# A change to a kernel

A Trainium2 kernel in Tile. Each change is traced through the code before it is run; then its result is given, and at the end why.

## The inputs

From the reference program:

~~~python
D_MODEL = 1024
BATCH = 1
SEQ = 512
DEPTH = 2
BLOCK = 128
RET_HEADS = 4
RET_DIM = 128
SB_HEADS = 8
SB_DIM = 64
DIFF_HEADS = 8
DIFF_DIM = 64
REL_BUCKETS = 32
REL_MAX_DIST = 128
D_FF = 2816
CONV_W = 3
ALPHA = (2 * DEPTH) ** 0.25
BETA = (8 * DEPTH) ** -0.25
LN_EPS = 1e-5
ROPE_BASE = 10000.0
RET_W = RET_HEADS * RET_DIM
SB_W = SB_HEADS * SB_DIM
EVEN_IN = 4 * RET_W + 3 * SB_W
EVEN_SPLITS = [RET_W, 2 * RET_W, 3 * RET_W, 4 * RET_W, 4 * RET_W + SB_W, 4 * RET_W + 2 * SB_W]
DIFF_W = DIFF_HEADS * 2 * DIFF_DIM
ODD_IN = 3 * DIFF_W
N_EVEN = (DEPTH + 1) // 2
N_ODD = DEPTH // 2
DEPTH_2 = 1
MEM_LEN = 256
EPS = 1e-6
SSD_INNER = 2 * D_MODEL
SSD_HEAD_DIM = 64
SSD_HEADS = SSD_INNER // SSD_HEAD_DIM
SSD_GROUPS = 4
SSD_HPG = SSD_HEADS // SSD_GROUPS
SSD_STATE = 128
SSD_CONV = 5
SSD_CHUNK = 128
SSD_XBC = SSD_INNER + 2 * SSD_GROUPS * SSD_STATE
ATTN_HEAD_DIM = 64
ATTN_Q_HEADS = D_MODEL // ATTN_HEAD_DIM
ATTN_KV_HEADS = 4
ATTN_WINDOW = 128
ATTN_BLOCK = 128
def setup_inputs(seed=0):
    out = dict(first_inputs(seed))
    for name, value in second_inputs(seed + 1).items():
        if name != "x":
            out[name + "_2"] = value
    return out
def setup_inputs(seed=0):
    import zlib
    import numpy as np
    out = dict(_drawn_inputs(seed))
    spreads = {}
    factors = {'lam_q1': 8.0,
     'lam_q2': 2.918,
     'lam_k2': 4.496,
     'subln_g': 8.0,
     'conv_b': 4.76,
     'norm_mix_g_2': 3.53,
     'conv_b_2': 3.3,
     'ssd_norm_g_2': 5.574,
     'attn_sink_2': 64.0,
     'norm_xattn_g_2': 8.0,
     'norm_mem_g_2': 8.0,
     'norm_ffn_g_2': 4.266,
     'norm_final_g_2': 8.058,
     'd_skip_2': 8.0}
    for name, (base, spread) in spreads.items():
        noise = np.random.default_rng([zlib.crc32(name.encode()), seed]).standard_normal(out[name].shape)
        drawn = base * np.exp(spread * noise) if base else spread * noise
        out[name] = __import__('jax').numpy.asarray(drawn.astype(out[name].dtype))
    for name, factor in factors.items():
        out[name] = (out[name] * factor).astype(out[name].dtype)
    return out
~~~

## The kernel

This version passes the check below. Parts that the changes do not touch are left out, as marked.

~~~python
import math
from contextlib import ExitStack
import numpy as np
import concourse.bass as bass
import concourse.tile as tile
from concourse import mybir
from concourse._compat import with_exitstack
F32 = mybir.dt.float32
F32R = mybir.dt.float32r
AF = mybir.ActivationFunctionType
ALU = mybir.AluOpType
AX = mybir.AxisListType
PSUM = bass.MemoryType.PSUM
DRAM = bass.MemoryType.DRAM
P = 128
S = 512
NT = 4
D = 1024
DFF = 2816
KF = DFF // P
MEM = 256
NEG = -1.0e30
ALPHA = (2 * 2) ** 0.25
LN_EPS = 1e-5
RMS_EPS = 1e-6
LAM_INIT = 0.8 - 0.6 * math.exp(-0.3 * 1)
EXP_SET = "natural_log_exp_and_others"
Z0, XS0, B0, C0, DT0, Q0, KV0, GS0, GA0 = 0, 2048, 4096, 4608, 5120, 5184, 6208, 6720, 7744
LAT = {"rms": 3.0, "ln": 4.5, "lnrms": 7.5}
PASS = 0.216
def _layout(parts):
    at, out = 0, {}
    for name, n in parts:
        out[name] = (at, n)
        at += n
    return out, at
_CL, _CN = _layout(
    [
        ("ident", P),
        ("le", P),
        ("ge", P),
        ("onehot", 640),
        ("rows", 4),
        ("delta", 16),
        ("rope", NT * 64),
        ("half", 1),
    ]
)
def _t5_bucket(rel):
    n = np.maximum(rel, 0)
    nf = np.maximum(n, 1).astype(np.float32)
    large = 16 + (
        np.log(nf / np.float32(16)) / np.float32(math.log(128 / 16)) * np.float32(16)
    ).astype(np.int32)
    return np.where(n < 16, n, np.minimum(large, 31))
def _constants():
    c = np.zeros((P, _CN), np.float32)
    def put(name, a):
        at, n = _CL[name]
        c[: a.shape[0], at : at + n] = a
    i = np.arange(P)
    put("ident", np.eye(P, dtype=np.float32))
    le = (i[:, None] <= i[None, :]).astype(np.float32)
    put("le", le)
    put("ge", le.T)
    rel = 511 - np.arange(640)
    oh = np.zeros((33, 640), np.float32)
    oh[_t5_bucket(rel), np.arange(640)] = 1.0
    oh[:, rel < 0] = 0.0
    oh[32, rel < 0] = NEG
    put("onehot", oh)
    gi, kind, head = (i // 32) % 2, (i // 8) % 4, i % 8
    rows = np.zeros((P, 4), np.float32)
    for k in range(4):
        rows[:, k] = kind == k
    put("rows", rows)
    put("delta", ((gi * 8 + head)[:, None] == np.arange(16)[None]).astype(np.float32))
    t = np.arange(S, dtype=np.float32)
    inv = (np.float32(10000.0) ** (-np.arange(32, dtype=np.float32) / np.float32(32))).astype(np.float32)
    ang = (t[:, None] * inv[None]).astype(np.float32)
    rope = np.stack([np.cos(ang), np.sin(ang)], 1).astype(np.float32)
    put("rope", rope.reshape(NT, P, 64).transpose(1, 0, 2).reshape(P, NT * 64))
    put("half", np.full((P, 1), -0.5, np.float32))
    inv = (np.float32(10000.0) ** (-np.arange(0, 128, 2, dtype=np.float32) / np.float32(128))).astype(np.float32)
    ang = (t[:, None] * inv[None]).astype(np.float32)
    lg = np.log(1.0 - 2.0 ** (-5.0 - np.arange(4, dtype=np.float64)))
    qd = np.exp(lg[None] * (np.arange(S)[:, None] - 256.0))
    kd = np.exp(lg[None] * (256.0 - np.arange(S)[:, None])) * 128.0**-0.5
    cs = np.stack([np.cos(ang), np.sin(ang)], 1).astype(np.float64)
    ret = np.stack([cs[:, :, None] * qd[:, None, :, None], cs[:, :, None] * kd[:, None, :, None]], 1)
    k = np.arange(64)
    sel = np.zeros((64, 2, P), np.float32)
    for b in range(2):
        src = (i // 64) * 32 + (2 * b + gi) * 8 + head
        sel[:, b] = k[:, None] == src[None]
    return c, ret.astype(np.float32).reshape(S, 2 * 2 * 4 * 64), sel.reshape(64, 2 * P)
class Net:
    def __init__(self, ctx, tc, t):
        self.tc, self.nc, self.t = tc, tc.nc, t
        nc = self.nc
        pool = lambda name, bufs, **k: ctx.enter_context(tc.tile_pool(name=name, bufs=bufs, **k))
        self.cp = pool("cp", 1)
        self.wr = pool("wr", 2)
        self.wp = pool("wp", 4)
        self.t4p = pool("t4p", 4)
        self.sm = pool("sm", 4)
        self.mmp = pool("mmp", 4, space=PSUM)
        self.n = 0
        self.c = self.cp.tile([P, _CN], F32, name="consts")
        nc.scalar.dma_start(self.c[:, :P], t["consts"][:, :P])
        self.ident = self.con("ident")
        self.x = self.cp.tile([P, NT, D], F32, name="x")
        self.xh = self.cp.tile([P, 8, S], F32R, name="xh")
        self.xl = self.cp.tile([P, 8, S], F32R, name="xl")
        names = ("norm_mix_g_2", "norm_xattn_g_2", "norm_mem_g_2", "norm_ffn_g_2")
        self.gains = self.cp.tile([P, 4, 8], F32, name="gains")
        self.gain_of = {n: i for i, n in enumerate(names)}
        self.lanes = []
        self.ready = 0
        self.asked, self.raws, self.split_q, self.taken = [], [], [], 0
        self.loaded = 0
    def start(self):
        nc, t = self.nc, self.t
        for i in range(NT):
            if i == 2:
                self._load()
                self._load()
            nc.sync.dma_start(self.x[:, i], t["x"][0, i * P : (i + 1) * P])
        nc.scalar.dma_start(self.c[:, P:], t["consts"][:, P:])
        rows = self.t4((8, 4, P))
        for n, i in self.gain_of.items():
            nc.scalar.dma_start(rows[:, i], t[n][0].rearrange("(f p) -> f p", p=P))
        for i in range(NT):
            self.to_x(self.x[:, i], i, self.mmt)
            yield 0.9
        ps = self.mmt((P, 4, 8))
        for i in range(4):
            nc.tensor.transpose(ps[:, i], rows[:, i], self.ident[:8, :8])
        nc.vector.tensor_copy(self.gains, ps)
        yield 0.1
    def con(self, name, parts=P):
        at, n = _CL[name]
        return self.c[:parts, at : at + n]
    def nm(self, base):
        self.n += 1
        return f"{base}_{self.n}"
    def mmt(self, shape=(P, S)):
        return self.mmp.tile(list(shape), F32, tag="mm", name=self.nm("mm"))
    def t4(self, shape=(P, D), dt=F32):
        return self.t4p.tile(list(shape), dt, tag="t4", name=self.nm("t4"))
    def small(self, n, parts=P):
        tag, bufs = ("s8", 28) if n <= 8 else ("s24", 6)
        return self.sm.tile([parts, n], F32, tag=tag, bufs=bufs, name=self.nm("sm"))
    def run(self, main):
        now, main_at, cond = 0.0, 0.0, None
        main_live = True
        while True:
            pick = None
            for lane in self.lanes:
                if not lane["q"]:
                    continue
                if lane["cond"] is not None and lane["cond"]():
                    lane["cond"] = None
                if lane["cond"] is None and lane["at"] <= now:
                    pick = lane
                    break
            if pick is None and main_live:
                if cond is not None and cond():
                    cond = None
                if cond is None and main_at <= now:
                    pick = "main"
            if pick is None:
                waits = [l["at"] for l in self.lanes if l["q"] and l["cond"] is None]
                if main_live and cond is None:
                    waits.append(main_at)
                if not waits:
                    assert not main_live and not any(l["q"] for l in self.lanes), "stuck"
                    return
                now = max(now, min(waits))
                continue
            gen = main if pick == "main" else pick["q"][0]
            try:
                v = next(gen)
            except StopIteration:
                if pick == "main":
                    main_live = False
                else:
                    pick["q"].pop(0)
                continue
            if callable(v):
                if pick == "main":
                    cond = v
                else:
                    pick["cond"] = v
            elif v >= 0:
                now += v
            elif pick == "main":
                main_at = now - v
            else:
                pick["at"] = now - v
    def lane(self):
        lane = {"q": [], "at": 0.0, "cond": None}
        self.lanes.append(lane)
        return lane
    def ask_cols(self, w, c0, n=2):
        wide = int(P * n)
        each = min(wide, P)
        src = w[:, c0 : c0 + wide].rearrange("(k p) c -> p k c", p=P)
        cuts = [(slice(None), slice(None), slice(i, i + each)) for i in range(0, wide, each)]
        self.asked.append((src, [P, 8, wide], cuts, (8, each)))
    def ask_rows(self, w, k0, nk, c0):
        src = w[k0 * P : (k0 + nk) * P, c0 : c0 + S].rearrange("(k p) c -> p k c", p=P)
        self.asked.append((src, [P, nk, S], [(slice(None), slice(2 * i, 2 * i + 2)) for i in range(nk // 2)], (2, S)))
    def ask_toks(self, w, c0):
        self.ask_rows(w, 0, 4, c0)
        self.ask_rows(w, 4, 4, c0)
    def _load(self):
        src, shape, cuts, form = self.asked[self.loaded]
        raw = self.wr.tile(shape, F32, tag="wraw", name=self.nm("wraw"))
        self.nc.sync.dma_start(raw, src)
        self.raws.extend((raw[c], form) for c in cuts)
        self.loaded += 1
    def _split(self):
        nc = self.nc
        raw, (a, b) = self.raws.pop(0)
        hi = self.wp.tile([P, a * b], F32R, tag="whi", name=self.nm("whi"))
        lo = self.wp.tile([P, a * b], F32R, tag="wlo", name=self.nm("wlo"))
        v = lambda x: x.rearrange("p (a b) -> p a b", a=a)
        nc.scalar.activation(v(hi), raw, AF.Copy)
        nc.vector.tensor_tensor(v(lo), raw, v(hi.bitcast(F32)), ALU.subtract)
        self.split_q.append((v(hi), v(lo)))
    def take(self, n=1, ahead=2):
        while len(self.split_q) < n + ahead:
            while len(self.raws) < 4 and self.loaded < len(self.asked):
                self._load()
            if not self.raws:
                break
            self._split()
        while len(self.raws) < 3 and self.loaded < len(self.asked):
            self._load()
        out, self.split_q = self.split_q[:n], self.split_q[n:]
        assert len(out) == n
        return out
    def mm3(self, out, ah, al, bh, bl, first, last):
        mm = self.nc.tensor.matmul
        mm(out, al, bh, start=first, stop=False)
        mm(out, ah, bl, start=False, stop=False)
        mm(out, ah, bh, start=False, stop=last)
    def evac2(self, ps, hi, lo):
        self.nc.scalar.activation(hi, ps, AF.Copy)
        self.nc.vector.tensor_tensor(lo, ps, hi.bitcast(F32), ALU.subtract)
    def feat(self, piece, xs=None, cols=slice(0, S), ps=None, n=S):
        hi, lo = piece
        if xs is None:
            xs = [(self.xh[:, k], self.xl[:, k]) for k in range(8)]
        ps = self.mmt((P, n)) if ps is None else ps
        for k, (h, l) in enumerate(xs):
            self.mm3(ps[:, cols], hi[:, k], lo[:, k], h[:, cols], l[:, cols], k == 0, k == 7)
        return ps
    def feats_by_half(self, n):
        pieces = self.take(n)
        out = [self.mmt() for _ in range(n)]
        for h in range(2):
            yield lambda: self.ready >= 2 * h + 2
            for p, ps in zip(pieces, out):
                self.feat(p, cols=slice(256 * h, 256 * h + 256), ps=ps)
                yield 12 * PASS
        return out
    def toks(self, evac, nt=NT, xs=None, wait=False, hold=None):
        xh, xl = (self.xh, self.xl) if xs is None else xs
# ... lines 271 to 283 left out
    def bcast(self, vec):
        g = self.t4()
        self.nc.scalar.dma_start(g, vec.partition_broadcast(P))
        return g
    def rsqrt(self, out, in_, scale, eps):
        nc = self.nc
        n = in_.shape[-1]
        v = self.small(n)
        nc.vector.tensor_scalar(v, in_, scale, eps, ALU.mult, ALU.add)
        nc.gpsimd.tensor_tensor(out, v, self.con("half").to_broadcast([P, n]), ALU.pow)
    def to_feat(self, src, t, xh, xl, ps_tile, gain=None):
        nc = self.nc
        ts = slice(t * P, (t + 1) * P)
        for h in range(2):
            ps = ps_tile((P, 4, P))
            ks = slice(4 * h, 4 * h + 4)
            for k in range(4):
# ... lines 301 to 305 left out
            for k in range(4):
# ... lines 307 to 309 left out
                nc.vector.scalar_tensor_tensor(xl[:, f, ts], ps[:, k], g, xh[:, f, ts].bitcast(F32), ALU.mult, ALU.subtract)
    def to_x(self, src, t, ps_tile, gain=None):
        assert self.ready == t
        self.to_feat(src, t, self.xh, self.xl, ps_tile, gain)
        self.ready = t + 1
    def ask_out(self, w, order):
        groups = [order[i : i + 2] for i in range(0, len(order), 2)]
        for h in range(2):
            for g in groups:
                if len(g) == 2 and g[1] == g[0] + 1:
                    self.ask_rows(w, 2 * g[0], 4, h * S)
                else:
                    for a in g:
                        self.ask_rows(w, 2 * a, 2, h * S)
    def out_proj(self, y, order, scale, norm, tail=2, conds=None):
        nc, tc = self.nc, self.tc
        self.ready = 0
        def mms(acc, t, a, piece):
            hi, lo = piece
            ts = slice(t * P, (t + 1) * P)
            for j in range(2):
                yh, yl = y[2 * a + j]
                self.mm3(
                    acc, yh[:, ts], yl[:, ts], hi[:, j], lo[:, j],
                    a == order[0] and j == 0, a == order[-1] and j == 1,
                )
        def add(acc, t, h):
            xt = self.x[:, t, h * S : (h + 1) * S]
            if scale == 1.0:
                nc.vector.tensor_tensor(xt, acc, xt, ALU.add)
            else:
                nc.vector.scalar_tensor_tensor(xt, xt, scale, acc, ALU.mult, ALU.add)
            norm.half(t, h)
        with tc.tile_pool(name=self.nm("accp"), bufs=4, space=PSUM, reuse_waits="tile") as accp:
            acct = lambda shape=(P, S): accp.tile(list(shape), F32, tag="acc", name=self.nm("acc"))
# ... lines 345 to 371 left out
class LayerNorm:
    def __init__(self, net, g, b, out=None):
        self.net, self.g, self.b, self.out = net, g, b, out
        self.st = {}
        self.done = 0
    def load(self):
        self.gt, self.bt = self.net.bcast(self.g), self.net.bcast(self.b)
    def half(self, t, h):
        net = self.net
        if h == 0:
            self.st[t] = net.small(12)
        net.nc.vector.bn_stats(self.st[t][:, 6 * h : 6 * h + 6], net.x[:, t, h * S : (h + 1) * S])
    def apply(self, t):
        net, nc = self.net, self.net.nc
        xt = net.x[:, t]
        mv = net.small(2)
        nc.vector.bn_aggr(mv, self.st[t])
        r = net.small(1)
        net.rsqrt(r, mv[:, 1:2], 1.0, LN_EPS)
        nc.vector.scalar_tensor_tensor(xt, xt, mv[:, 0:1], self.gt, ALU.subtract, ALU.mult)
        nc.vector.scalar_tensor_tensor(xt, xt, r, self.bt, ALU.mult, ALU.add)
    def finish(self, t, ps_tile):
        net, nc = self.net, self.net.nc
        xt = net.x[:, t]
        self.apply(t)
        if self.out is not None:
            nc.scalar.dma_start(self.out[0, t * P : (t + 1) * P], xt)
        yield -LAT["ln"]
        if self.out is None:
            net.to_x(xt, t, ps_tile)
        self.done += 1
        yield 0.9
class RmsNorm:
    def __init__(self, net, g, out=None, first=None):
        self.net, self.g, self.out, self.first = net, g, out, first
        self.st = {}
        self.done = 0
    def load(self):
        if self.first is not None:
            self.first.load()
        if self.out is not None:
            self.gt = self.net.bcast(self.net.t[self.g])
    def half(self, t, h):
        net = self.net
        if self.first is not None:
            self.first.half(t, h)
            return
        if h == 0:
            self.st[t] = net.small(2)
        junk = net.t4((P, S))
        net.nc.scalar.activation(junk, net.x[:, t, h * S : (h + 1) * S], AF.Square, accum_out=self.st[t][:, h : h + 1])
    def finish(self, t, ps_tile):
        net, nc = self.net, self.net.nc
        xt = net.x[:, t]
        h = net.t4()
        ss = net.small(1)
        if self.first is not None:
            self.first.apply(t)
            nc.scalar.activation(h, xt, AF.Square, accum_out=ss)
        else:
            nc.vector.tensor_tensor(ss, self.st[t][:, 0:1], self.st[t][:, 1:2], ALU.add)
        r2 = net.small(1)
        net.rsqrt(r2, ss, 1.0 / D, RMS_EPS)
        if self.out is not None:
            nc.vector.scalar_tensor_tensor(h, xt, r2, self.gt, ALU.mult, ALU.mult)
            nc.sync.dma_start(self.out[0, t * P : (t + 1) * P], h)
        else:
            nc.vector.tensor_scalar(h, xt, r2, None, ALU.mult)
        yield -LAT["rms"] if self.first is None else -LAT["lnrms"]
        if self.out is None:
            net.to_x(h, t, ps_tile, self.g)
        self.done += 1
        yield 0.9
class Raw:
    def __init__(self, net, out):
        self.net, self.out, self.done = net, out, 0
    def load(self):
        pass
    def half(self, t, h):
        pass
    def finish(self, t, ps_tile):
        self.net.nc.sync.dma_start(self.out[0, t * P : (t + 1) * P], self.net.x[:, t])
        self.done += 1
        yield 0.0
def load_cols(net, pool, name, dram, n, reps):
    nc = net.nc
    out = pool.tile([P, reps, n], F32, name=name)
    rows = net.t4((n, reps, P))
    nc.scalar.dma_start(rows, dram.rearrange("r (f p) -> f r p", p=P))
    ps = net.mmt((P, reps, n))
    for r in range(reps):
        nc.tensor.transpose(ps[:, r], rows[:, r], net.ident[:n, :n])
    nc.vector.tensor_copy(out, ps)
    return out
def ask_even(net):
    w_in, w_out = net.t["w_in_even"][0], net.t["w_out_even"][0]
    net.ask_cols(w_in, 4 * S, 1)
    net.ask_cols(w_in, 4 * S + P, 1)
    net.ask_cols(w_in, 5 * S)
    net.ask_toks(w_in, 3 * S)
    net.ask_toks(w_in, 6 * S)
    net.ask_toks(w_in, 0)
    net.ask_cols(w_in, 4 * S + 256)
    net.ask_cols(w_in, 5 * S + 256)
    net.ask_toks(w_in, S)
    net.ask_toks(w_in, 2 * S)
    net.ask_out(w_out, [2, 3, 0, 1])
def even_mixer(net, norm):
    nc, tc = net.nc, net.tc
    with ExitStack() as es:
        pool = es.enter_context(tc.tile_pool(name="even", bufs=1, reuse_waits="tile"))
        b8 = lambda name, shape, dt=F32: pool.tile(list(shape), dt, tag="b8", bufs=8, name=name)
        q2 = lambda base, dt=F32: pool.tile([P, S], dt, tag="q2", bufs=12, name=net.nm(base))
        lanes = [net.lane(), net.lane()]
        left = {"stick": 16, "ret": 4}
        with tc.tile_pool(name="ebig", bufs=2, space=PSUM, reuse_waits="tile") as bigp:
            def queries_keys(first=None):
                out = []
                for i in range(4):
                    if first is not None:
                        ps = first[i]
                    else:
                        ps = net.feat(net.take()[0])
                        yield 24 * PASS
                    a = q2("sqk")
                    nc.scalar.activation(a, ps, AF.Copy, scale=0.125 if i < 2 else 1.0)
                    out.append(a)
                return out
            def attend(half, qk):
                for j in range(2):
                    for qb in reversed(range(NT)):
                        lanes[j]["q"].append(stick(net, bigp, q2, qk[j], qk[2 + j], sv, 2 * half + j, qb, ysh, ysl, left))
            first = yield from net.feats_by_half(4)
            qk = yield from queries_keys(first)
            rg = b8("rg", (P, NT, S))
            yield from net.toks(lambda i, ps: nc.scalar.activation(rg[:, i], ps, AF.Silu))
            ysh, ysl = b8("ysh", (P, 4, S), F32R), b8("ysl", (P, 4, S), F32R)
            tc.keep_in_program_order(nc.scalar.preload_act_table_set(EXP_SET))
            sv = b8("sv", (P, NT, S))
            yield from net.toks(lambda i, ps: nc.vector.tensor_copy(sv[:, i], ps))
            attend(0, qk)
            ret = Retention(net, b8, q2, rg)
            yield from net.toks(ret.evac_qk(0))
            qk = yield from queries_keys()
            attend(1, qk)
            yield from net.toks(ret.evac_qk(1))
            ret.vt = b8("rv", (P, NT, S))
            yield from net.toks(lambda i, ps: nc.scalar.activation(ret.vt[:, i], ps, AF.Copy))
            ret.yh, ret.yl = b8("yrh", (P, 4, S), F32R), b8("yrl", (P, 4, S), F32R)
            for h in range(4):
                lanes[h % 2]["q"].append(ret.head(h, left))
            yield lambda: left["stick"] == 0
        y = [(ret.yh[:, k], ret.yl[:, k]) for k in range(4)] + [(ysh[:, k], ysl[:, k]) for k in range(4)]
        ok = {2: 4, 3: 4, 0: 2, 1: 0}
        yield from net.out_proj(y, [2, 3, 0, 1], ALPHA, norm, conds=lambda a: lambda: left["ret"] <= ok[a])
        for l in lanes:
            net.lanes.remove(l)
def stick(net, bigp, q2, sq, sk, sv, hp, qb, yh, yl, left):
    nc = net.nc
    n = (qb + 1) * P
    qs = slice(qb * P, n)
    z = bigp.tile([P, 2, S], F32, tag="big", name=net.nm("z"))[:, :, :n]
    for i in range(2):
        r = slice(64 * i, 64 * i + 64)
        nc.tensor.matmul(z[:, i], sq[r, qs], sk[r, :n], start=True, stop=True)
    t1 = net.t4((P, 2, S))[:, :, :n]
    nc.scalar.activation(t1, z, AF.Abs)
    nc.scalar.activation(t1, t1, AF.Exp, scale=-1.0)
    nc.scalar.activation(t1, t1, AF.Ln, bias=1.0)
    nc.vector.scalar_tensor_tensor(t1, z, 0.0, t1, ALU.max, ALU.add)
    sel = dict(pattern=[[0, 2], [-1, P]], compare_op=ALU.is_gt, base=0, channel_multiplier=1)
    nc.gpsimd.affine_select(out=t1[:, :, qs], in_=t1[:, :, qs], fill=0.0, **sel)
    for i in range(2):
        nc.vector.tensor_tensor_scan(t1[:, i, ::-1], t1[:, i, ::-1], t1[:, i, ::-1], 0.0, ALU.add, ALU.bypass)
    nc.vector.tensor_tensor(t1, z, t1, ALU.subtract)
    nc.gpsimd.affine_select(out=t1[:, :, qs], in_=t1[:, :, qs], fill=NEG, **sel)
    yield 2 * n * 0.00167
    yield -(2.0 + n * 0.012)
    nc.scalar.activation(t1, t1, AF.Exp)
    yield -(0.4 + n * 0.0017)
    aT = []
    for i in range(2):
        tp = net.mmt((P, NT, P))
        for b in range(qb + 1):
            nc.tensor.transpose(tp[:, b], t1[:, i, b * P : (b + 1) * P], net.ident)
        a = q2("aT").rearrange("p (b q) -> p b q", b=NT)
        if i == 0:
            nc.vector.tensor_copy(a[:, : qb + 1], tp[:, : qb + 1])
        else:
            nc.scalar.activation(a[:, : qb + 1], tp[:, : qb + 1], AF.Copy)
        aT.append(a)
        yield (qb + 1) * 0.11
    yield -1.5
    ps = net.mmt((P, P))
    for i in range(2):
        h = 2 * hp + i
        for b in range(qb + 1):
            nc.tensor.matmul(ps[64 * i : 64 * i + 64], sv[:, b, 64 * h : 64 * h + 64], aT[i][:, b], start=b == 0, stop=b == qb)
    net.evac2(ps, yh[:, hp, qs], yl[:, hp, qs])
    left["stick"] -= 1
    yield 2 * (qb + 1) * 0.22
class Retention:
    def __init__(self, net, b8, q2, rg):
        self.net, self.b8, self.q2, self.g = net, b8, q2, rg
        self.tab = net.t["ret_tab"].rearrange("(n p) (a b c) -> n p a b c", p=P, a=2, b=2)
        self.qkT = {}
    def evac_qk(self, a):
        net, nc = self.net, self.net.nc
        dst = self.qkT[a] = self.b8(f"r{a}T", (P, 4, S))
        lane = net.lane()
        def evac(i, ps):
            tab = self.q2("rtab").rearrange("p (a b) -> p a b", a=2)
            nc.scalar.dma_start(tab, self.tab[i, :, a])
            pv = ps.rearrange("p (h r d) -> p h r d", h=4, r=2)
            cs = [
                tab[:, j].rearrange("p (h d) -> p h d", h=4).unsqueeze(2).to_broadcast([P, 4, 2, 64])
                for j in range(2)
            ]
            rab = net.t4((P, 2, 4, 2, 64))
            ra, rb = rab[:, 0], rab[:, 1]
            nc.vector.tensor_tensor(ra, pv, cs[0], ALU.mult)
            nc.vector.tensor_tensor(rb, pv[:, :, ::-1], cs[1], ALU.mult)
            nc.gpsimd.tensor_tensor(ra[:, :, 0], ra[:, :, 0], rb[:, :, 0], ALU.subtract)
            nc.gpsimd.tensor_tensor(ra[:, :, 1], ra[:, :, 1], rb[:, :, 1], ALU.add)
            lane["q"].append(flip(i, ra))
        def flip(i, ra):
            yield -8.0
            tp = net.mmt((P, 4, P))
            for h in range(4):
                nc.tensor.transpose(tp[:, h], ra[:, h].rearrange("p r d -> p (r d)"), net.ident)
            nc.scalar.activation(dst[:, :, i * P : (i + 1) * P], tp, AF.Copy)
            yield 0.44
            if i == NT - 1:
                net.lanes.remove(lane)
        return evac
    def head(self, h, left):
        net, nc = self.net, self.net.nc
        qT, kT = self.qkT[0], self.qkT[1]
        sT = []
        for b in range(NT):
            n = S - b * P
            s = self.q2("rsT")
            sT.append(s)
            ps = net.mmt()
            nc.tensor.matmul(ps[:, :n], kT[:, h, b * P : (b + 1) * P], qT[:, h, b * P :], start=True, stop=True)
            nc.vector.tensor_tensor(s[:, :P], ps[:, :P], net.con("le"), ALU.mult)
            if n > P:
                nc.scalar.activation(s[:, P:n], ps[:, P:n], AF.Copy)
# ... lines 620 to 649 left out
def ask_odd(net):
    w_in, w_out = net.t["w_in_odd"][0], net.t["w_out_odd"][0]
    for hp in range(4):
        if hp % 2 == 0:
            net.ask_toks(w_in, 2 * D + hp * 256)
        net.ask_cols(w_in, hp * 256)
        net.ask_cols(w_in, D + hp * 256)
    net.ask_out(w_out, [0, 1, 2, 3])
def odd_mixer(net, norm):
    nc, tc, t = net.nc, net.tc, net.t
    with ExitStack() as es:
        pool = es.enter_context(tc.tile_pool(name="odd", bufs=1, reuse_waits="tile"))
        q2 = lambda base, dt=F32: pool.tile([P, S], dt, tag="q2", bufs=18, name=net.nm(base))
        one = lambda name, shape: pool.tile(list(shape), F32, name=name)
        with tc.tile_pool(name="obig", bufs=2, space=PSUM, reuse_waits="tile") as bigp:
            bias = rel_table(net, es, pool, bigp)
            neglam, gain = lam_and_gain(net, one)
            yh = pool.tile([P, 8, S], F32R, name="oyh")
            yl = pool.tile([P, 8, S], F32R, name="oyl")
            lanes = [net.lane(), net.lane()]
            done = set()
            for hp in range(4):
# ... lines 672 to 685 left out
                for j in range(2):
                    h = 2 * hp + j
                    lanes[j]["q"].append(diff_head(net, bigp, q2, h, qk[j], qk[2 + j], v, bias, neglam, gain, yh, yl, done))
            y = [(yh[:, k], yl[:, k]) for k in range(8)]
            yield lambda: len(done) == 8
# ... lines 691 to 695 left out
def rel_table(net, es, pool, bigp):
    nc, tc = net.nc, net.tc
    dp = es.enter_context(tc.tile_pool(name="odram", bufs=1, space=DRAM))
    aug = pool.tile([33, 8], F32, name="rel_aug")
    nc.vector.memset(aug, 1.0)
    nc.scalar.dma_start(aug[:32], net.t["rel_bias"])
    ps = bigp.tile([P, 2, S], F32, tag="big", name="rel_ps")
# ... lines 703 to 708 left out
    scratch = dp.tile([8, P, 641], F32, name="rel_rows")
    nc.scalar.dma_start(scratch[:, :, :640], row.unsqueeze(1).to_broadcast([8, P, 640]))
    out = pool.tile([P, 8, S], F32, name="rel_tab")
    src = scratch[:, :, :]
    src = bass.AP(tensor=src.tensor, offset=src.offset + 127, ap=[[640, P], [P * 641, 8], [1, S]])
    nc.scalar.dma_start(out, src)
    return out
def lam_and_gain(net, one):
    nc, t = net.nc, net.t
# ... lines 718 to 730 left out
    nc.vector.tensor_scalar(gain, gain, 1.0 - LAM_INIT, None, ALU.mult)
    return lam, gain
def diff_head(net, bigp, q2, h, sq, sk, v, bias, neglam, gain, yh, yl, done):
    nc = net.nc
# ... lines 735 to 737 left out
    for qb in range(NT):
        n = (qb + 1) * P
        qs = slice(qb * P, n)
        z = bigp.tile([P, 2, S], F32, tag="big", name=net.nm("z"))[:, :, :n]
# ... lines 742 to 751 left out
        nm = net.small(2)
# ... lines 753 to 814 left out
def ask_branch(net, br, g):
    for c in range(2):
        net.ask_rows(br, 4 * g, 4, c * S)
def hybrid_mixer(net):
    nc, tc = net.nc, net.tc
    with ExitStack() as es:
        dp = es.enter_context(tc.tile_pool(name="hdram", bufs=1, space=DRAM))
        spill = dp.tile([S, D], F32, name="x_spill")
        bigp = es.enter_context(tc.tile_pool(name="hbig", bufs=2, space=PSUM, reuse_waits="tile"))
        acc = net.x.rearrange("p a (b c) -> p (a b) c", c=S)
        kv = {}
        with tc.tile_pool(name="ssd", bufs=1, reuse_waits="tile") as pool:
            yield from Ssd(net, pool, bigp, acc, spill).main()
        with tc.tile_pool(name="swa", bufs=1, reuse_waits="tile") as pool:
            yield from window_attention(net, pool, bigp, acc)
        for i in range(NT):
            nc.scalar.dma_start(net.x[:, i], spill[i * P : (i + 1) * P])
class Ssd:
    def __init__(self, net, pool, bigp, acc, spill):
        self.net, self.pool, self.bigp, self.acc, self.spill = net, pool, bigp, acc, spill
        self.xt, self.B, self.C, self.y, self.done, self.pairs = {}, {}, {}, {}, set(), {}
    def q2(self, base, dt=F32):
        return self.pool.tile([P, S], dt, tag="q2", bufs=28, name=self.net.nm(base))
    def main(self):
        net, nc, pool, t = self.net, self.net.nc, self.pool, self.net.t
        self.lanes = [net.lane(), net.lane(), net.lane()]
        self.zs = pool.tile([P, NT, S], F32, tag="z", bufs=1, name="z0")
        self.setup()
        yield from net.toks(self.evac_z, wait=True)
        for i in range(NT):
            nc.scalar.dma_start(self.spill[i * P : (i + 1) * P], net.x[:, i])
        (p,) = net.take()
        ps = net.mmt()
        hi, lo = p
        for k in range(8):
            net.mm3(ps[:64], hi[:, k], lo[:, k], net.xh[:, k], net.xl[:, k], k == 0, k == 7)
        yield 24 * PASS
        self.lanes[2]["q"].append(self.decays(ps))
        for g in range(4):
            yield from self.xbc(g)
            self.spawn(g)
            if g:
                yield lambda: g - 1 in self.done
                yield from self.branch(g - 1)
                self.zs = pool.tile([P, NT, S], F32, tag="z", bufs=1, name=f"z{g}")
                self.zready = -1
                yield from net.toks(self.evac_z)
            self.zready = g
        yield lambda: 3 in self.done
        yield from self.branch(3)
        for l in self.lanes:
            net.lanes.remove(l)
    def setup(self):
        net, nc, pool, t = self.net, self.net.nc, self.pool, self.net.t
        one = lambda name, shape, dt=F32: pool.tile(list(shape), dt, name=name)
# ... lines 870 to 891 left out
    def evac_z(self, i, ps):
        net, nc = self.net, self.net.nc
        z = self.zs[:, i]
        nc.scalar.activation(z, ps, AF.Tanh, scale=0.5)
        nc.vector.scalar_tensor_tensor(z, z, 1.0, ps, ALU.add, ALU.mult)
    def decays(self, ps):
        net, nc = self.net, self.net.nc
# ... lines 899 to 945 left out
        self.base, self.stat = [], []
        k = net.con("rows")
        for b in range(2):
            for src, sides in ((cum, "mv"), (sv, "st")):
# ... lines 950 to 968 left out
        ps = net.mmt((P, NT, 64))
# ... lines 970 to 976 left out
    def conv(self, ps, f):
        nc = self.net.nc
        a = self.q2("xc")
        nc.scalar.activation(a, ps, AF.Identity, bias=self.cb[:, 0, f : f + 1], scale=self.cw[:, 2, f : f + 1])
        for tap in (0, 1, 3, 4):
            o = tap - 2
            dst, src = (slice(-o, S), slice(0, S + o)) if o < 0 else (slice(0, S - o), slice(o, S))
            nc.vector.scalar_tensor_tensor(a[:, dst], ps[:, src], self.cw[:, tap, f : f + 1], a[:, dst], ALU.mult, ALU.add)
        th = self.q2("xth")
        nc.scalar.activation(th, a, AF.Tanh)
        nc.vector.scalar_tensor_tensor(a, th, 1.0, a, ALU.add, ALU.mult)
        return a
    def xbc(self, g):
        net, nc = self.net, self.net.nc
        lane = self.lanes[2]
# ... lines 992 to 1003 left out
    def flip(self, g, xs):
        net, nc = self.net, self.net.nc
        yield -5.0
        xt = self.q2("xt").rearrange("p (c f) -> p c f", c=NT)
        tp = net.mmt((P, NT, P))
        for c in range(NT):
            nc.tensor.transpose(tp[:, c], xs[:, c * P : (c + 1) * P], net.ident)
        nc.scalar.activation(xt, tp, AF.Copy)
        self.xt[g].append(xt)
        yield 0.44
    def keys(self, g):
        net, nc = self.net, self.net.nc
        yield -5.0
        B, C = self.B[g], self.C[g]
# ... lines 1018 to 1022 left out
        ps = net.mmt((P, NT, P))
# ... lines 1024 to 1029 left out
    def spawn(self, g):
        left = {"n": 4}
        for j in range(4):
            self.lanes[j % 2]["q"].append(self.pair(g, j, left))
        self.lanes[1]["q"].append(self.finish(g, left))
    def pair(self, g, j, left):
        net, nc, bigp = self.net, self.net.nc, self.bigp
        b, gi = divmod(g, 2)
        bt, cb = self.pairs[g]
        C, xt = self.C[g], self.xt[g][j]
        x4 = xt.rearrange("p c (h d) -> p c h d", h=2)
        big = lambda n: bigp.tile([P, 2, S], F32, tag="big", name=net.nm(n))
        at = lambda d: 32 * d + 8 * g + 2 * j
# ... lines 1043 to 1056 left out
        E = []
        for d in range(2):
            f = big("seg")
            fv = f.rearrange("p a (c h l) -> p (a c) h l", c=2, h=2)
            r = slice(64 * d, 64 * d + 64)
# ... lines 1062 to 1075 left out
        yield -1.0
        st = big("st").rearrange("p a (c f) -> p a c f", c=4)
        for d in range(2):
            for c in range(3):
# ... lines 1080 to 1100 left out
        yield 1.8
        yo = big("yo").rearrange("p a (c f) -> p a c f", c=4)
        for d in range(2):
            for c in range(3):
# ... lines 1105 to 1118 left out
    def finish(self, g, left):
        net, nc = self.net, self.net.nc
# ... lines 1121 to 1132 left out
        for k in range(4):
# ... lines 1134 to 1136 left out
            yh, yl = (self.pool.tile([P, S], F32R, tag="yT", bufs=8, name=net.nm("yT")) for _ in range(2))
# ... lines 1138 to 1145 left out
        net, nc = self.net, self.net.nc
# ... lines 1147 to 1160 left out
def window_attention(net, pool, bigp, acc):
    nc, tc, t = net.nc, net.tc, net.t
    b8 = lambda name, shape, dt=F32: pool.tile(list(shape), dt, tag="b8", bufs=7, name=name)
    one = lambda name, shape: pool.tile(list(shape), F32, name=name)
    lanes = [net.lane(), net.lane()]
# ... lines 1166 to 1177 left out
    def turn(src, n, i, dst):
        pv = src.rearrange("p (h r d) -> p h r d", h=n, r=2)
        cs = [rope[:, i, a].unsqueeze(1).unsqueeze(1).to_broadcast([P, n, 2, 32]) for a in range(2)]
        rab = pool.tile([P, 2, n, 2, 32], F32, tag="rt", bufs=3, name=net.nm("rt"))
        ra, rb = rab[:, 0], rab[:, 1]
        nc.vector.tensor_tensor(ra, pv, cs[0], ALU.mult)
        nc.vector.tensor_tensor(rb, pv[:, :, ::-1], cs[1], ALU.mult)
        for o in dst(ra):
            nc.gpsimd.tensor_tensor(o[:, :, 0], ra[:, :, 0], rb[:, :, 0], ALU.subtract)
            nc.gpsimd.tensor_tensor(o[:, :, 1], ra[:, :, 1], rb[:, :, 1], ALU.add)
        return ra
    def flip(src, i, dst, scale):
        yield -5.0
        tp = net.mmt((P, 4, P))
        for k in range(4):
            nc.tensor.transpose(tp[:, k], src[:, k * P : (k + 1) * P], net.ident)
        nc.scalar.activation(dst[:, :, i * P : (i + 1) * P], tp, AF.Copy, scale=scale)
        count["flip"] += 1
        yield 0.44
    def evac_kv(i, ps):
        nc.scalar.activation(v[:, i], ps[:, 256:], AF.Copy)
        dup = net.t4((P, 4, 2, 2, 32))
        turn(ps[:, :256], 4, i, lambda ra: [dup[:, :, a] for a in range(2)])
        flips["q"].append(flip(dup.rearrange("p h a r d -> p (h a r d)"), i, kT, 1.0))
    def evac_q(qT):
        def evac(i, ps):
            ra = turn(ps, 8, i, lambda ra: [ra])
            flips["q"].append(flip(ra.rearrange("p h r d -> p (h r d)"), i, qT, 0.125))
        return evac
    yield from net.toks(evac_kv, hold=few)
    y = {}
    for half in range(2):
        qT = b8(f"qT{half}", (P, 4, S))
        yield from net.toks(evac_q(qT), hold=few)
        want = 4 * half + 8
        for kv in (2 * half, 2 * half + 1):
            y[kv] = b8(f"wy{kv}", (P, 2, 2, S), F32R)
            for qb in range(NT):
                lanes[qb % 2]["q"].append(
                    window_item(net, pool, bigp, qT[:, 2 * (kv % 2) : 2 * (kv % 2) + 2], kT, v, mask, sink, kv, qb, y[kv], count, want)
                )
    th_a = [None, None]
# ... lines 1220 to 1226 left out
        ps = net.feat(net.take()[0])
# ... lines 1228 to 1236 left out
        ps = net.feat(net.take()[0], xs)
# ... lines 1238 to 1245 left out
def window_item(net, pool, bigp, qT, kT, v, mask, sink, kv, qb, y, count, want):
# ... lines 1247 to 1256 left out
    for a in range(2):
        z = bigp.tile([P, 2, S], F32, tag="big", name=net.nm("z"))[:, :, :n]
# ... lines 1259 to 1268 left out
    nm = net.small(4)
# ... lines 1270 to 1285 left out
    for b in range(nb):
# ... lines 1287 to 1289 left out
        p = pool.tile([P, S], F32, tag="pT", bufs=6, name=net.nm("pT"))
# ... lines 1291 to 1307 left out
def ask_cross(net):
    q = lambda n: net.t[n + "_2"][0]
    net.ask_out(q("w_mix_out"), [0, 1, 2, 3])
    for i in range(4):
        net.ask_cols(q("w_xattn_kv"), i * 256)
    for i in range(4):
        net.ask_cols(q("w_xattn_q"), i * 256)
    for i in range(2):
        net.ask_toks(q("w_xattn_kv"), D + i * S)
    net.ask_out(q("w_xattn_out"), [0, 1, 2, 3])
def cross_attention(net, norm0, norm1):
    nc, tc, t = net.nc, net.tc, net.t
    with tc.tile_pool(name="cross", bufs=1, reuse_waits="tile") as pool:
        one = lambda name, shape, dt=F32: pool.tile(list(shape), dt, name=name)
        mh, ml = one("memh", (P, 8, MEM), F32R), one("meml", (P, 8, MEM), F32R)
        lane = net.lane()
# ... lines 1324 to 1334 left out
        lanes = [net.lane(), net.lane()]
        pT = [one(f"xpT{i}", (P, 4, S)) for i in range(2)]
        count = {"n": 0}
        for hp in range(2):
            qx = [pool.tile([P, S], F32, tag="qx", bufs=8, name=net.nm("qx")) for _ in range(4)]
# ... lines 1340 to 1370 left out
        net.rsqrt(r, ss, 1.0 / D, RMS_EPS)
        nc.vector.scalar_tensor_tensor(h, m, r, g, ALU.mult, ALU.mult)
        yield -8.0
        net.to_feat(h, i, mh, ml, net.mmt)
        yield 0.9
def cross_item(net, pool, hp, qb, qx, kx, pT, count):
    nc = net.nc
    qs = slice(qb * P, (qb + 1) * P)
    z = net.mmt((P, 2, MEM))
    for i in range(2):
        for d in range(2):
            nc.tensor.matmul(z[:, i], qx[2 * i + d][:, qs], kx[:, 4 * hp + 2 * i + d], start=d == 0, stop=d == 1)
    nm = net.small(2)
    nc.vector.tensor_reduce(nm, z, AX.X, ALU.max)
    nc.vector.tensor_scalar(nm, nm, -1.0, None, ALU.mult)
    s = pool.tile([P, 2, MEM], F32, tag="xs", bufs=3, name=net.nm("xs"))
    l = net.small(2)
    yield 1.7
    yield -1.0
    for i in range(2):
        nc.scalar.activation(s[:, i], z[:, i], AF.Exp, bias=nm[:, i : i + 1], accum_out=l[:, i : i + 1])
    rl = net.small(2)
    nc.vector.reciprocal(rl, l)
    for i in range(2):
        nc.vector.tensor_scalar(s[:, i], s[:, i], rl[:, i : i + 1], None, ALU.mult)
    yield -2.5
    tp = net.mmt((P, 4, P))
    for i in range(2):
        for b in range(2):
            nc.tensor.transpose(tp[:, 2 * i + b], s[:, i, b * P : (b + 1) * P], net.ident)
    nc.vector.tensor_copy(pT[:, :, qs], tp)
    count["n"] += 1
    yield 0.44
def ask_ffn(net, w_up, w_down):
    for f0 in range(0, KF, 2):
        net.ask_cols(w_up, f0 * P)
        net.ask_cols(w_up, DFF + f0 * P)
    net.ask_out(w_down, list(range(KF // 2)))
def ffn(net, name, conv, gate_first, norm):
    nc, tc = net.nc, net.tc
    scale = ALPHA if conv is not None else 1.0
    with tc.tile_pool(name=name, bufs=1, reuse_waits="tile") as pool:
        if conv is not None:
            cw = load_cols(net, pool, f"cw{name}", conv[0], 2 * KF, 3)
            cb = load_cols(net, pool, f"cb{name}", conv[1], 2 * KF, 1)
        gh = pool.tile([P, KF, S], F32R, name=f"gh{name}")
        gl = pool.tile([P, KF, S], F32R, name=f"gl{name}")
        first = yield from net.feats_by_half(2)
        for f0 in range(0, KF, 2):
            acc = [net.t4((P, 2, S)) for _ in range(2)]
            for s in range(2):
                gate = (s == 0) == gate_first
                for j in range(2):
                    f = f0 + j
                    if first:
                        ps = first.pop(0)
                    else:
                        ps = net.feat(net.take()[0])
                        yield 24 * PASS
                    a = acc[j][:, s]
                    if conv is not None:
                        col = s * KF + f
                        nc.scalar.activation(a, ps, AF.Identity, bias=cb[:, 0, col : col + 1], scale=cw[:, 2, col : col + 1])
                        for tap in (1, 2):
                            nc.vector.scalar_tensor_tensor(
                                a[:, tap:], ps[:, : S - tap], cw[:, 2 - tap, col : col + 1], a[:, tap:],
                                ALU.mult, ALU.add,
                            )
                        if gate:
                            nc.scalar.activation(a, a, AF.Silu)
                        other = acc[j][:, 0]
                    else:
                        if gate:
                            nc.scalar.activation(a, ps, AF.Silu)
                        other = acc[j][:, 0]
                        if s == 1:
                            nc.vector.tensor_tensor(a, ps, other, ALU.mult)
                    if s == 1:
                        if conv is not None:
                            nc.vector.tensor_tensor(a, a, other, ALU.mult)
                        net.evac2(a, gh[:, f], gl[:, f])
        yield from net.out_proj([(gh[:, k], gl[:, k]) for k in range(KF)], list(range(KF // 2)), scale, norm)
@with_exitstack
def network(ctx: ExitStack, tc: tile.TileContext, t, out, stop=99):
    nc = tc.nc
    net = Net(ctx, tc, t)
    q = lambda n: t[n + "_2"][0]
    def ln(n, layer, last):
        return LayerNorm(net, t[f"ln{n}_g"][layer], t[f"ln{n}_b"][layer], out if last else None)
    conv = lambda l: (t["conv_w"][l], t["conv_b"][l : l + 1])
    phases = [
        (lambda: ask_even(net), lambda: even_mixer(net, ln(1, 0, stop == 1))),
        (lambda: ask_ffn(net, t["w_up"][0], t["w_down"][0]), lambda: ffn(net, "f0", conv(0), False, ln(2, 0, stop == 2))),
    ]
    phases += [
        (lambda: ask_odd(net), lambda: odd_mixer(net, ln(1, 1, stop == 3))),
        (lambda: ask_ffn(net, t["w_up"][1], t["w_down"][1]), lambda: ffn(net, "f1", conv(1), False, ln(2, 1, stop == 4))),
    ]
    rms = lambda n, last, first=None: RmsNorm(net, n + "_2", out if last else None, first)
    if stop > 4:
        phases[3] = (phases[3][0], lambda: ffn(net, "f1", conv(1), False, rms("norm_mix_g", False, ln(2, 1, False))))
    phases += [
        (lambda: ask_hybrid(net), lambda: hybrid_mixer(net)),
        (
            lambda: ask_cross(net),
            lambda: cross_attention(net, rms("norm_xattn_g", False), Raw(net, out) if stop == 6 else rms("norm_ffn_g", False)),
        ),
        (
            lambda: ask_ffn(net, q("w_ffn_in"), q("w_ffn_out")),
            lambda: ffn(net, "f2", None, True, Raw(net, out) if stop == 7 else RmsNorm(net, "norm_final_g_2", out)),
        ),
    ]
    phases = phases[: stop]
    for ask, _ in phases:
        ask()
    def main():
        lane = net.lane()
        lane["q"].append(net.start())
        for _, phase in phases:
            yield from phase()
    net.run(main())
_INS = [
    "x", "w_in_even", "w_out_even", "w_in_odd", "w_out_odd", "lam_q1", "lam_k1", "lam_q2", "lam_k2", "subln_g",
    "rel_bias", "w_up", "conv_w", "conv_b", "w_down", "ln1_g", "ln1_b", "ln2_g", "ln2_b", "mem_2", "norm_mix_g_2",
    "w_in_2", "conv_w_2", "conv_b_2", "dt_bias_fwd_2", "dt_bias_bwd_2", "a_log_fwd_2", "a_log_bwd_2",
    "d_skip_2", "ssd_norm_g_2", "attn_sink_2", "w_branch_ssd_2", "w_branch_attn_2", "w_mix_out_2",
    "norm_xattn_g_2", "norm_mem_g_2", "w_xattn_q_2", "w_xattn_kv_2", "w_xattn_out_2", "norm_ffn_g_2",
    "w_ffn_in_2", "w_ffn_out_2", "norm_final_g_2",
]
def build(inputs, **kw):
    import concourse.bacc as _bacc
    nc = _bacc.Bacc("TRN2", target_bir_lowering=False, num_devices=1)
    arrays = {f"in_{n}_dram": np.ascontiguousarray(inputs[n]) for n in _INS}
    arrays["in_consts_dram"], arrays["in_ret_tab_dram"], arrays["in_sel_dram"] = _constants()
    t = {
        n[3:-5]: nc.dram_tensor(n, a.shape, mybir.dt.from_np(a.dtype), kind="ExternalInput").ap()
        for n, a in arrays.items()
    }
    out = nc.dram_tensor("out_0_dram", (1, S, D), F32, kind="ExternalOutput").ap()
    with tile.TileContext(nc) as tc:
        network(tc, t, out, **kw)
    return nc, arrays
def kernel(**inputs):
    from concourse.bass_utils import run_bass_kernel_spmd as _run
    nc, arrays = build(inputs)
    r = _run(nc, [arrays], core_ids=[0])
    return r.results[0]["out_0_dram"]
~~~

## The check

Each version is built for the chip and then run in the instruction-level simulator with its race detector on. The run must end, and the outputs must be finite and agree with the reference within bounds. A version can fail by a data race, a semaphore race, a deadlock, NaN or inf, wrong values, a read of memory that it has not written, or a refusal by the build. The simulator fills memory that was never written with NaN and refuses most reads of bytes that still belong to an earlier tile. Tile gives a tile its slot at its first write; tiles of one tag take their slots in the order in which the code first writes them, while other ready work may be reordered; a deadlock over slots is found when the kernel is built. The race detector takes semaphore waits and drains, with what follows from them, as order. Queue order serves between TensorE's matmuls and transposes, except in the row-tile case below; on another engine it does not order a compute instruction's write after an earlier compute instruction's read, whatever the distance. It also counts as data races, when nothing orders them, two engines on one PSUM bank and 32-partition quadrant, reads included; two matmuls from different row tiles of one tiling mode into one bank and quadrant; and two Pool instructions in which different Q7 cores both read or both write the same 16 partitions, the cores being counted from each operand's start partition. A wait on an engine's compute instruction covers its earlier compute instructions. Most reads of SBUF or PSUM bytes last written under another tensor's name are refused, padding included.

## Change 1, to the kernel above

~~~diff
--- before.py
+++ after.py
@@ -130,9 +130,14 @@
         rows = self.t4((8, 4, P))
         for n, i in self.gain_of.items():
             nc.scalar.dma_start(rows[:, i], t[n][0].rearrange("(f p) -> f p", p=P))
+        return self._start(rows)
+    def _start(self, rows):
+        nc = self.nc
         for i in range(NT):
             self.to_x(self.x[:, i], i, self.mmt)
             yield 0.9
+            if i:
+                yield -4.0
         ps = self.mmt((P, 4, 8))
         for i in range(4):
             nc.tensor.transpose(ps[:, i], rows[:, i], self.ident[:8, :8])
@@ -1483,9 +1488,9 @@
     phases = phases[: stop]
     for ask, _ in phases:
         ask()
+    lane = net.lane()
+    lane["q"].append(net.start())
     def main():
-        lane = net.lane()
-        lane["q"].append(net.start())
         for _, phase in phases:
             yield from phase()
     net.run(main())
~~~

### Trace

1. Hunks, in order.
   - `start` no longer yields. It becomes a plain function that emits the x loads, two `_load()` calls, the consts and the gain rows, then returns `self._start(rows)`.
   - `_start` holds the four `to_x` calls (PSUM tag "mm" through `self.mmt`, buffers `xh`/`xl`) and the gains transposes. After i = 1, 2, 3 it adds `yield -4.0`.
   - In `network`, lane creation and `net.start()` move out of `main` to before `net.run(main())`.

2. Names and inputs. `start` needs `self.asked`, and the move places it after `for ask, _ in phases: ask()`, so `_load` finds entries 0 and 1. `rows` is passed as an argument and is written by the four `nc.scalar.dma_start(rows[:, i], ...)` before the transposes read it. `self.ident` reads `c[:, :P]`, loaded in `__init__`. Nothing here is unwritten.

3. Do the weight loads get stuck now that they come earlier? `wr` has 2 slots. Loads 0 and 1 (one cut each) take them, with x tiles 2 and 3 behind them on the sync queue. `take(4)` then sees 2 raws and loads entry 2, giving 4 raws. That DMA waits for the split of raw 0, which needs only load 0, already ahead of it. This closes.

4. `take(4)` also asks for 2 pieces ahead. Six splits meet `wp` bufs=4, so splits 5 and 6 wait for pieces 0 and 1 to be released. They are emitted before the last `to_x` work, but that work does not depend on them and ready work may pass them. By itself this shows no cycle.

5. Order in `run` before the change. The lane list was empty, so main ran first and stopped at `yield lambda: self.ready >= 2 * h + 2`. The lane was then picked at every turn, because `yield 0.9` only advances `now`. All four `to_x` calls and the gains transposes were emitted before the first `feat`. `mmt` tiles get slots at first write, so those short-lived tiles came before the four accumulators.

6. Order in `run` after the change, by hand:
   - now 0: lane, `to_x(0)`; now 0.9, and i = 0 adds no delay.
   - `to_x(1)`, ready = 2; now 1.8. `yield -4.0` sets `pick["at"] = now - v` = 5.8.
   - main: `feats_by_half(4)`, `take(4)`, four `mmt()` tiles A, B, C, D not yet written. Its condition for h = 0 is ready >= 2, which is true.
   - main: `feat` of piece 0, columns 0:256, first write of A. 12 * 0.216 = 2.592, so now 4.392, below 5.8.
   - main: piece 1, first write of B; now 6.984.
   - lane (5.8 is past): `to_x(2)`, ready = 3; now 7.884, then at = 11.884.
   - main: piece 2, first write of C; now 10.476.
   - lane not due; main: piece 3, first write of D; now 13.068.
   - lane due: `to_x(3)`.

7. Are there slots for `to_x(2)`? `self.mmp = pool("mmp", 4, space=PSUM)` and `mmp.tile(..., tag="mm")` give 4 slots. A and B hold two. `to_feat` writes one tile per half through `ps = ps_tile((P, 4, P))`, and each is free once its evacuation has read it. Two slots remain, so this call goes through, and C and D then take the slots it releases.

8. Are there slots for `to_x(3)`? A, B, C and D hold all four. Each is still to be written by the h = 1 pass, `cols=slice(256 * h, 256 * h + 256)` = 256:512, and is read only later in `queries_keys(first)` by `nc.scalar.activation(a, ps, AF.Copy, ...)`. None can be released before those columns are computed.

9. What does the h = 1 pass need? It is generated under ready >= 4, and its matmuls read `h[:, cols]` of `xh`/`xl` at columns 256:512. Columns 384:512 are written only by `to_x(3)`, from its PSUM tiles. So `to_x(3)` waits for an accumulator slot, the accumulators wait for their second half, and that half waits for `to_x(3)`. The cycle is closed.

10. Can reordering break it? Tiles of one tag are first written in code order, and D's first write precedes those of `to_x(3)`. Starting the `to_x(3)` transposes early is therefore not allowed. `bigp` is another pool, and no other "mm" slot exists. The omitted lines of `to_feat` hold transposes and evacuations.

11. Weighing. Names, loads and the `wr` ring hold. The delay interleaves `to_x` with the half-width projections, so four accumulators pin all four "mm" slots before the last x tile is transposed. This does not depend on timing on the chip, since the generator order is fixed in Python. The forecast is a slot deadlock found when the kernel is built, ahead of any race or value check.

Verdict before the run: it deadlocks (chance of passing: 3 in 100).

### Result

The version deadlocked.

~~~text
DeadlockException: Deadlock detected!
Tile whi_19_149 (needed by I-151, InstActivation from kernel.py::234) is waiting for a slot of tag 'whi' of pool 'wp' (bufs=4); all of that tag's slots are held by whi_12_135, whi_14_139, whi_17_145, whi_9_129.
Tile wraw_21_153 (needed by I-154, InstDMACopy from kernel.py::225) is waiting for a slot of tag 'wraw' of pool 'wr' (bufs=2); all of that tag's slots are held by wraw_11_133, wraw_16_143.
Tile mm_30_273 (needed by I-274, InstMatmult from kernel.py::307) is waiting for a slot of tag 'mm' of pool 'mmp' (bufs=4); all of that tag's slots are held by mm_24_159, mm_25_160, mm_26_161, mm_27_162.
If the tiles on a line above must be live at the same time, raise bufs= for their tag or give some of them another tag.
  line 1520, in kernel: nc, arrays = build(inputs)
  line 1515, in build: with tile.TileContext(nc) as tc:
~~~

## Trying a fix

Steps 8 and 9 found it: `mm_24_159` to `mm_27_162` are the four accumulators, and `mm_30_273` is the first tile of `to_x(3)`, with bufs=4. The `whi` and `wraw` waits follow, since those pieces await the second pass. `yield -4.0` is the fault: it is too long.

~~~diff
--- before.py
+++ after.py
@@ -138,5 +138,5 @@
             yield 0.9
             if i:
-                yield -4.0
+                yield -2.0
         ps = self.mmt((P, 4, 8))
         for i in range(4):
~~~

The 2.0 delay is below the 2.592 of one half-width piece, so the order becomes A, `to_x(2)`, B, `to_x(3)`, C, gains, D. At most two accumulators are held at `to_x(3)`, and three at the gains tile, which needs one slot. The `whi` wait ends once the second pass runs. A new risk is a later shortage that the first deadlock hid, but all of the lane's work now precedes D, so this looks likely to pass. Chance of passing: 90 in 100.

The patched version passed the check.

The run confirms that the patched version builds and passes the check; it was not run on a chip. The patch cures the fault and keeps the early emission and all three delays. It gives up part of the interleaving: two half-width pieces, not four, now come before `to_x(3)`. The margin rests on 2.0 staying below 2.592. Another place would be the condition `if i:`, so that the delay is kept after i = 1 alone. By the same hand schedule two accumulators would then be held at `to_x(3)`, but that version was not run.

## Why change 1 failed

The rule that decides the case is the check's own: a tag's tiles are first written in code order, and each takes its slot at that write. A tile behind four holders can therefore not be passed ahead of them. In the passing kernel before the change, the lane ran all `to_x` calls before the first `feat`, so no accumulator held a slot while x was transposed.

On a chip. The build stops while the instructions are being ordered, so no program exists and nothing reaches a chip.

The trace in hindsight. Steps 6, 8 and 9 decided it, and the schedule of step 6 recounts exactly. Step 4 is right that six splits meet four slots and make no cycle alone; the result shows those waits as followers of the `mm` cycle. Step 3 stops at entry 2, while `take(4)` also loads entries 3, 4 and 5; `wraw_21` is entry 5. Steps 7 and 9 lean partly on left-out lines of `to_feat`; the wait of `mm_30` at a matmul supports them. Step 3 opens with a false premise, "now that they come earlier". Before the change `main` ran first, and its `take(4)` emitted entries 0 to 5 ahead of every x load. Now entries 0 and 1 come behind x tiles 0 and 1, so they come later against the x loads. The forecast does not rest on this. The patched version bears out the cycle: with the shorter delay, the same hand schedule puts `to_x(3)` behind two accumulators, and the build goes through.

To carry over. When a change interleaves a producer with half-finished PSUM accumulators, count the slots of their shared tag at each later step of the producer that needs one. If the accumulators hold all of them and cannot be finished without that step, it is a cycle.
